# A change to a kernel

A Trainium2 kernel in Tile. Each change is traced through the code before it is run; then its result is given, and at the end why.

## The inputs

From the reference program:

~~~python
D_MODEL = 1024
BATCH = 1
SEQ = 128
DEPTH = 2
DEC_BATCH = 1
DEC_SEQ = 1024
PAST_LEN = 128
GRID_W = 64
RWKV_HEAD = 64
N_RWKV = 4
D_RWKV = N_RWKV * RWKV_HEAD
LORA_W = 64
LORA_A = 64
GN_EPS = 64e-5
MLA_HEADS = 8
MLA_NOPE = 64
MLA_ROPE = 32
MLA_V = 64
D_MLA = MLA_HEADS * MLA_V
Q_RANK = 256
KV_RANK = 128
ROPE_BASE = 10000.0
ROPE_PAIRS_AXIS = MLA_ROPE // 4
SOFTMAX_SCALE = (MLA_NOPE + MLA_ROPE) ** -0.5
Q_BLOCK = 128
LRU_BLOCKS = 4
LRU_BLOCK = 64
D_LRU = LRU_BLOCKS * LRU_BLOCK
CONV_W = 4
CONV_LEFT = 2
LRU_C = 8.0
IN_SIZES = (D_RWKV, D_RWKV, D_RWKV, D_RWKV, Q_RANK, KV_RANK, MLA_ROPE, D_MLA, D_LRU, D_LRU)
D_IN = sum(IN_SIZES)
D_MIX = D_RWKV + D_MLA + D_LRU
ALPHA = (2 * DEPTH) ** 0.25
OUT_INIT = (8 * DEPTH) ** -0.25
LN_EPS = 1e-5
kernel_name = "hybrid_rwkv7_mla_rglru_diffusion_step"
~~~

The reference program's inputs, by name, type and shape:

~~~text
x_prompt: float32 [1, 128, 1024]
x_sample: float32 [1, 1024, 1024]
state_rwkv: float32 [1, 2, 2, 4, 64, 64]
cache_mla_ckv: float32 [1, 2, 128, 128]
cache_mla_krope: float32 [1, 2, 128, 32]
state_lru: float32 [1, 2, 2, 256]
c: float32 [1, 1024]
c_ctx: float32 [1024]
w_mod: float32 [2, 1024, 3072]
b_mod: float32 [2, 3072]
w_in: float32 [2, 1024, 2464]
rw_w0: float32 [2, 2, 256]
rw_w1: float32 [2, 2, 1024, 64]
rw_w2: float32 [2, 2, 64, 256]
rw_a0: float32 [2, 2, 256]
rw_a1: float32 [2, 2, 1024, 64]
rw_a2: float32 [2, 2, 64, 256]
rw_kk: float32 [2, 256]
rw_ka: float32 [2, 256]
rw_rk: float32 [2, 4, 64]
rw_lnx_g: float32 [2, 256]
rw_lnx_b: float32 [2, 256]
mla_qnorm: float32 [2, 256]
mla_wuq: float32 [2, 256, 768]
mla_kvnorm: float32 [2, 128]
mla_wukv: float32 [2, 128, 1024]
lru_conv_w: float32 [2, 4, 256]
lru_conv_b: float32 [2, 256]
lru_wa: float32 [2, 2, 4, 64, 64]
lru_ba: float32 [2, 2, 256]
lru_wx: float32 [2, 2, 4, 64, 64]
lru_bx: float32 [2, 2, 256]
lru_lambda: float32 [2, 2, 256]
w_out: float32 [2, 1024, 1024]
ln_g: float32 [2, 1024]
ln_b: float32 [2, 1024]
~~~

## The kernel

This version passes the check below. Parts that the changes do not touch are left out, as marked.

~~~python
import math
from contextlib import ExitStack
import numpy as np
import concourse.bass as bass
import concourse.tile as tile
from concourse import bass_utils, mybir
from concourse._compat import with_exitstack
F32 = mybir.dt.float32
F32R = mybir.dt.float32r
AF = mybir.ActivationFunctionType
ALU = mybir.AluOpType
AX = mybir.AxisListType
ADD, SUB, MUL, POW, MAX = ALU.add, ALU.subtract, ALU.mult, ALU.pow, ALU.max
L = 2
D = 1024
NS = 1024
NP = 128
NT = NS + NP
NTILE = NT // 128
KT = D // 128
# ... lines 21 to 23 left out
H = 8
# ... lines 25 to 28 left out
SM_SCALE = 96 ** -0.5
LWS = -0.5 * math.exp(-0.5)
NKS = 128 + NS
CQ_AT = 4
ORDER = (2,3,8,0,1,4,5,6,7)
PROMPT_AT = ((0, 0), (9, 4))
XW = 1154
V_BM, V_W0, V_A0, V_KK, V_KA, V_RK, V_QN, V_KVN = 0, 24, 28, 32, 34, 36, 38, 40
# ... lines 37 to 42 stand in the diff
                  wukv_in, lruw_in, wout_in, st_in, ckvc_in, krc_in,
                  x_out, st_out, ckv_out, kr_out, lru_out, dbg=None, layers=L):
    nc = tc.nc
    dbg = dbg or {}
    PS = bass.MemoryType.PSUM
    cp = ctx.enter_context(tc.tile_pool(name="cp", bufs=1))
    sb = ctx.enter_context(tc.tile_pool(name="sb", bufs=1))
    dr = ctx.enter_context(tc.tile_pool(name="dr", bufs=1, space=bass.MemoryType.DRAM))
    pp = ctx.enter_context(tc.tile_pool(name="pp", bufs=1, space=PS))
    BUFS = {"t": 10, "rw2": 8, "q": 6, "pe": 4, "ls": 2, "ep": 2, "kp": 5, "mxb": 1, "sm": 6, "smr": 2, "abz": 2}
    WORDS = {"t": 3072, "rw2": 516, "ep": 256}
    uid = [0]
    def T(tag, shape, dt=F32, bufs=None):
        uid[0] += 1
        return sb.tile(shape, dt, name=f"{tag}_{uid[0]}", tag=tag, bufs=bufs or BUFS[tag])
    def shaped(v, shape):
        names = "abcdefg"[:len(shape) - 1]
        if len(names) == 1:
            return v
        return v.rearrange(f"p ({' '.join(names)}) -> p {' '.join(names)}", **dict(zip(names[:-1], shape[1:-1])))
    def W(tag, shape, dt=F32):
        n = int(np.prod(shape[1:]))
        return shaped(T(tag, [128, WORDS.get(tag, 512)], dt)[: shape[0], :n], shape)
    def cut(t, at, shape):
        return shaped(t[: shape[0], at:at + int(np.prod(shape[1:]))], shape)
    PB = {"a": 2, "b": 2, "pv": 1, "cx": 1, "rw": 2}
    def P(tag="a"):
        uid[0] += 1
        return pp.tile([128, 512], F32, name=f"ps_{tag}_{uid[0]}", tag=tag, bufs=PB[tag])
    dma = nc.sync.dma_start
    mm = nc.tensor.matmul
    act = nc.scalar.activation
    vtt, vts, vstt = nc.vector.tensor_tensor, nc.vector.tensor_scalar, nc.vector.scalar_tensor_tensor
    gtt = nc.gpsimd.tensor_tensor
    def tap(name, ap, idx=None):
        if name in dbg:
            dma(dbg[name] if idx is None else dbg[name][idx], ap)
# ... lines 80 to 92 left out
    two = cp.tile([128, 64], F32, name="two")
    nc.vector.memset(two, 2.0)
    def rsqrt(out, in_, n, eps, tag="sm"):
        t = T(tag, [128, 16])
        nc.vector.tensor_scalar(t[:, :n], in_, float(eps), None, op0=ADD)
        gtt(out, t[:, :n], nhalf.to_broadcast([128, n]), op=POW)
# ... lines 99 to 102 left out
    ct = T("sm", [128, 16])
    act(ct, cT.rearrange("p a b -> p (a b)"), AF.Tanh, scale=0.5)
    vstt(ct, ct, 1.0, cT.rearrange("p a b -> p (a b)"), ADD, MUL)
    nc.vector.tensor_scalar(cS[:, :, 0:2], ct.rearrange("p (a b) -> p b a", a=2), 0.5, None, op0=MUL)
    def dram(shape, name, bufs=1):
        uid[0] += 1
        return dr.tile(shape, F32, name=f"{name}_{uid[0]}", tag=name, bufs=bufs)
    x1_d = dram([NT, D], "x1_d")
    def mm3(ps, pairs):
        n = len(pairs)
        for i_, (ah, al, bh, bl) in enumerate(pairs):
            mm(ps, lhsT=ah, rhs=bh, start=i_ == 0, stop=False)
            mm(ps, lhsT=ah, rhs=bl, start=False, stop=False)
            mm(ps, lhsT=al, rhs=bh, start=False, stop=i_ == n - 1)
    def load_split(dst_h, dst_l, src):
        n = src.shape[2]
        for o in range(0, n, 128):
            m = min(128, n - o)
            for k in range(0, KT, 4):
                raw = W("kp", [128, 4, m])
                dma(raw, src[:, k:k + 4, o:o + m])
                nc.scalar.copy(dst_h[:, k:k + 4, o:o + m], raw)
                vtt(dst_l[:, k:k + 4, o:o + m], raw, dst_h[:, k:k + 4, o:o + m], op=SUB)
    def adaln_begin(l):
        vec = sb.tile([128, NV], F32, name=f"vec{l}", tag="vec", bufs=2)
        dma(vec, vec_in[l])
        modT = sb.tile([128, 16, 2], F32, name=f"modT{l}", tag="modT", bufs=2)
        return vec, modT, dram([2, D], "grow_d", 2)
    def adaln(l, ada, n0, n1, tag, half_=None, pt=None):
        vec, modT, gate_row = ada
        cw = 256 if tag == "t" else 128
        kw = KT if tag == "t" else 4
        for n in range(n0, n1):
            for o in range(0, 256, cw) if half_ is None else [128 * half_]:
                wm = [W(tag, [128, kw, cw]) for _ in range(KT // kw)]
                for i, w in enumerate(wm):
                    dma(w, wmod_in[l, n, :, kw * i:kw * i + kw, o:o + cw])
                ps = P(pt or "a")
                for k in range(KT):
                    g = k % 4
                    mm(ps[32 * g:32 * g + 32, :cw], lhsT=cS[:, k, :], rhs=wm[k // kw][:, k % kw, :], start=k < 4, stop=k >= 4)
                row = W("ep", [128, cw])
                nc.vector.tensor_copy(row, ps[:, :cw])
                pm = P(pt or "rw")
                nj = cw // 128
                if n < 8:
                    m0 = 2 * n + o // 128
                    for j in range(nj):
                        mm(pm[:, 2 * j:2 * j + 2], lhsT=row[:, 128 * j:128 * j + 128], rhs=sel, start=True, stop=True)
                    vtt(modT[:, m0:m0 + nj, :], pm[:, 0:2 * nj].rearrange("p (j s) -> p j s", s=2),
                        vec[:, V_BM + m0:V_BM + m0 + nj, None].to_broadcast([128, nj, 2]), op=ADD)
                else:
                    mm(pm[0:2, :cw], lhsT=sel, rhs=row, start=True, stop=True)
                    gr = W("ep", [128, cw])
                    nc.vector.tensor_copy(gr[0:2], pm[0:2, :cw])
                    dma(gate_row[:, 256 * (n - 8) + o:256 * (n - 8) + o + cw], gr[0:2])
        if n1 == 8 and half_ != 0:
            nc.vector.tensor_scalar(modT[:, 8:16, :], modT[:, 8:16, :], 1.0, None, op0=ADD)
    def first_weights(l):
        wh, wl = W("t", [128, KT, 288], F32R), W("t", [128, KT, 288], F32R)
        load_split(wh, wl, wtk_in[l, :, :, 0:288])
        return wh, wl
    ada = adaln_begin(0)
    adaln(0, ada, 0, 8, "t")
    w1 = first_weights(0)
    for l in range(layers):
# ... lines 169 to 172 left out
        hv = sb.tile([128, 24], F32, name=f"hv{l}", tag="hv", bufs=2)
# ... lines 174 to 178 left out
        nc.vector.tensor_scalar(omk, kah, -1.0, 1.0, op0=MUL, op1=ADD)
        sp = sb.tile([128, 24], F32, name=f"sp{l}", tag="sp", bufs=2)
        lam = vec[:, V_LAM:V_LAM + 4]
        y_, z_, z2, p_, m4sp = (sp[:, 4 * i:4 * i + 4] for i in range(5))
        nc.vector.tensor_scalar(p_, lam, -1.0, None, op0=MUL)
        vtt(y_, lam, p_, op=ALU.min)
        act(y_, y_, AF.Exp)
        nc.vector.tensor_scalar(z_, y_, 2.0, None, op0=ADD)
        nc.vector.reciprocal(z_, z_)
        vtt(z_, z_, y_, op=MUL)
        vtt(z2, z_, z_, op=MUL)
        nc.vector.memset(m4sp, 1.0 / 17.0)
        for n_ in (15, 13, 11, 9, 7, 5, 3, 1):
            vtt(m4sp, m4sp, z2, op=MUL)
            nc.vector.tensor_scalar(m4sp, m4sp, 1.0 / n_, None, op0=ADD)
        vtt(m4sp, m4sp, z_, op=MUL)
        nc.vector.tensor_scalar(p_, p_, 0.0, -4.0, op0=MAX, op1=MUL)
        vstt(m4sp, m4sp, -8.0, p_, MUL, ADD)
        Ub = {}
        xs_ = {}
        def load_x(i):
            xs_[i] = [W("rw2", [128, 512]) for _ in range(2)]
            for j in range(2):
                dma(xs_[i][j], (x_in if l == 0 else x1_d)[128 * i:128 * i + 128, 512 * j:512 * j + 512])
        def make_u(i):
            b, bt = divmod(i, 3)
# ... lines 205 to 207 left out
            st = T("sm", [128, 16])
# ... lines 209 to 214 left out
            cs = slice(128 * bt, 128 * bt + 128)
# ... lines 216 to 246 left out
        def u_tile(i):
            h_, l_ = Ub[i // 3]
            cs = slice(128 * (i % 3), 128 * (i % 3) + 128)
# ... lines 250 to 254 left out
        for n_, i in enumerate(ORDER):
# ... lines 256 to 318 left out
        for i in range(NTILE):
# ... lines 320 to 340 left out
            for j in range(2):
                h_, l_ = (t_[:, 128 * bt:128 * bt + 128] for t_ in cqs[b % 2][j])
# ... lines 343 to 365 left out
        def lru_piece(f, p):
# ... lines 367 to 371 left out
            st = lru[f]
# ... lines 373 to 375 left out
            for e in range(2):
# ... lines 377 to 381 left out
                tr, a_, q_ = W("rw2", [128, n]), W("rw2", [128, n]), W("rw2", [128, n])
# ... lines 383 to 413 left out
        ada_todo = [(l, ada, n, h_) for n in range(8, 12) for h_ in range(2)] if l == 0 else []
# ... lines 415 to 422 left out
        for n_, t in enumerate(order):
# ... lines 424 to 429 left out
            for j in range(NBLK):
                ps = P("a")
                bs = slice(BLK * j, BLK * j + BLK)
                cs = slice(6 * j, 6 * j + 6)
# ... lines 434 to 466 left out
            if t == FT_R + 1:
# ... lines 468 to 472 left out
                inv = T("smr", [128, 36])
# ... lines 474 to 481 left out
                for f in range(2):
                    for jj in range(NBLK):
                        ib = W("rw2", [128, 3, 128])
                        for eo in range(2):
                            src = inv_d[3 * jj:3 * jj + 3, f, eo, :]
# ... lines 487 to 494 left out
            ada_todo = ada_todo[1:] if n_ >= 0 else ada_todo
# ... lines 496 to 511 left out
        kt = [shaped(t_[:, 0:2 * NKS].bitcast(F32R), [128, 2, NKS]) for t_ in ktT]
        def val(i):
            return V0[:, i, :] if i < 6 else V1[:, 512 * (i - 6):512 * (i - 5)] if i < 9 else Vp
        for i in range(10):
            ps = P("a")
            ks = slice(128 * i, 128 * i + 128)
            mm3(ps, [(ckvh[:, ks], ckvl[:, ks], wv[0], wv[1])])
            nc.scalar.copy(val(i), ps)
        ktp = [t_[:, 2 * NKS:2 * NKS + 512].bitcast(F32R) for t_ in ktT]
# ... lines 521 to 523 left out
        for n_, (k_, n) in enumerate(ktz):
# ... lines 525 to 529 left out
        for o, n, src in ((0, 128, krc_in[l]), (128, 512, krT_d[:, 128:640]), (640, 512, krT_d[:, 640:1152]), (NKS, 128, krT_d[:, NKS:NKS + 128])):
            raw = W("pe", [128, 512])
            dma(raw[64:96, :n], src)
            for b in range(2):
# ... lines 534 to 538 left out
                nc.scalar.copy(dh, rr)
                vtt(dl, rr, dh, op=SUB)
        w2 = sb.tile([128, 2, 256], F32, name=f"w2_{l}", tag="w2", bufs=1)
        dma(w2, w2_in[l])
        lnx = sb.tile([128, 2, 2, 64], F32, name=f"lnx{l}", tag="lnx", bufs=1)
        for eo in range(2):
# ... lines 545 to 547 left out
        sets = [T("t", [128, 3072]) for _ in range(3)]
        s3, s4, s5 = (T("t", [128, 3072]) for _ in range(3))
        wsets = []
        for i in range(3):
            wsets.append(dict(
                ezr=cut(sets[i], 0, [128, 2, 2, 2, 2, 2, 64]),
                bkt=cut(sets[i], 2048, [128, 2, 2, 2, 2, 64]),
                abr=cut(s3, 1024 * i, [128, 2, 2, 2, 64]),
                tt=cut(s3, 1024 * i + 512, [128, 2, 2, 2, 64])))
# ... lines 557 to 559 left out
        svs = [cut(s5, 256 + 512 * i, [128, 2, 2, 2, 64]) for i in range(2)]
        U8 = [128, 2, 4, 64]
        Of, Bd, BdT, HT = cut(s5, 1280, U8), cut(V1, 1536, U8), cut(V1, 2048, U8), cut(V1, 2560, U8)
# ... lines 563 to 567 left out
        fl3 = lambda t: t.rearrange("p a b c -> p (a b c)")
        flat = lambda t: t.rearrange("p a b -> p (a b)")
        def prep_window(w, fc, bc):
            w.update(fc=fc, bc=bc)
            ezr, bkt, abr = w["ezr"], w["bkt"], w["abr"]
            abz = w["abz"] = W("abz", [128, 2, 2, 2, 64])
# ... lines 574 to 577 left out
            S8 = [128, 2, 2, 2, 64]
            tw, ta = W("rw2", S8), W("rw2", S8)
            for d in range(2):
                pl = P("rw")
                plv = pl.rearrange("p (a s f t) -> p a s f t", a=2, s=2, f=2)
                rows = slice(64 * d, 64 * d + 64)
# ... lines 584 to 592 stand in the diff
            f8 = lambda t: t.rearrange("p d s f t -> p (d s f) t")
            lw_, Lc = tw, W("rw2", S8)
            nc.vector.tensor_scalar(fl(lw_), fl(tw), LWS, LWS, op0=MUL, op1=ADD)
            nc.vector.tensor_tensor_scan(f2(Lc)[:, 0], rst, f2(lw_)[:, 0], 0.0, op0=MUL, op1=ADD)
            nc.vector.tensor_tensor_scan(f2(Lc)[:, 1, ::-1], rst, f2(lw_)[:, 1, ::-1], 0.0, op0=MUL, op1=ADD)
            eLx, eL, eLm = W("rw2", S8), lw_, Lc
            gtt(fl(eLx), fl(Lc), fl(lw_), op=SUB)
            act(fl(eLx), fl(eLx), AF.Exp)
            act(fl(eL), fl(Lc), AF.Exp)
            act(fl(eLm), fl(Lc), AF.Exp, scale=-1.0)
            wc = w["wc"] = T("wc", [128, 2, 2, 2], bufs=4)
# ... lines 604 to 606 left out
            kx = W("rw2", S8)
            for f in range(2):
                act(f4(kx)[:, :, f, :], f4(ta)[:, :, f, :], AF.Identity, scale=kah[:, f:f + 1], bias=omk[:, f:f + 1])
            vtt(f4(kx), f4(kx), k4, op=MUL)
            t1 = ta
            vstt(t1.rearrange("p d s f t -> p (d s) (f t)"), t1.rearrange("p d s f t -> p (d s) (f t)"), 1.0,
                 nkk4.rearrange("p a f t -> p a (f t)"), ADD, MUL)
            bk8 = bk.rearrange("p d s f o t -> p (d s f) o t")
            vstt(bk8[:, :, 1, :], f8(t1), -0.5, f8(eLm), MUL, MUL)
            for eo in range(2):
                R_ = slice(64 * eo, 64 * eo + 64)
                ez = ezr[R_, eo].rearrange("p d s f z t -> p (d s) f z t")
                vtt(ez[:, :, :, 0, :], nkk4[R_], f4(eLx)[R_], op=MUL)
                gtt(ez[:, :, :, 1, :], r4[R_], f4(eL)[R_], op=MUL)
                vtt(bk8[R_, :, 2 - 2 * eo, :], f8(kx)[R_], f8(eLm)[R_], op=MUL)
            bkf = bk.rearrange("p d s f o t -> p d s f (o t)")
            for s in range(2):
                for eo in range(2):
                    pa = P("rw")
                    R_ = slice(64 * eo, 64 * eo + 64)
                    K_ = slice(64 * (1 - eo), 64 * (1 - eo) + 64)
                    o = 64 * (1 - eo)
                    pav = pa.rearrange("p (d f c) -> p d f c", d=2, f=2)
                    for d in range(2):
# ... lines 631 to 636 stand in the diff
                    nc.scalar.copy(abz[R_, :, s], pav[R_, :, :, 0:64])
                    nc.scalar.copy(abr[R_, :, s], pav[R_, :, :, 64:128])
            for d in range(2):
                v_ = abr[:, d].rearrange("p s f t -> p (s f) t")
                gtt(v_, v_, mask[:, d, None, 64:128].to_broadcast([128, 4, 64]), op=MUL)
            for eo in range(2):
                pb = P("rw")
                pbv = pb.rearrange("p (d s f k) -> p d s f k", d=2, s=2, f=2)
                R_ = slice(64 * eo, 64 * eo + 64)
                o = 64 * (1 - eo)
                for d in range(2):
# ... lines 648 to 653 stand in the diff
            for d in range(2):
                for eo in range(2):
                    R_ = slice(64 * eo, 64 * eo + 64)
                    dst = N_d[d, 0, eo, 0:64, :]
                    dma(bass.AP(tensor=dst.tensor, offset=dst.offset, ap=[[64, 64], [2 * 4160, 4], [1, 64]]),
                        abz[R_, d].rearrange("p s f t -> p (s f) t"))
                    gtt(Of[R_, d].rearrange("p a (b c) -> p a b c", b=4), abz[R_, d].rearrange("p s f (b c) -> p (s f) b c", b=4),
                        omask[R_, d, None, :, None].to_broadcast([64, 4, 4, 16]), op=MUL)
            for d in range(2):
                src = N_d[d, 0, 0, 0:1, 0:1]
                dma(U_[96 * d:96 * d + 32], bass.AP(tensor=src.tensor, offset=src.offset, ap=[[1040, 32], [64, 16], [1, 16]]))
# ... lines 665 to 667 left out
            for t in range(15, 0, -1):
# ... lines 669 to 671 left out
                vtt(X[0:64, 0:t, t:16], X[0:64, 0:t, t:16], tv, op=ADD)
            nc.scalar.copy(XO[0:32], X[0:32])
            nc.vector.tensor_copy(flat(XO)[32:64], flat(X)[32:64, ::-1])
            nc.scalar.copy(XO[64:96], X[0:32].rearrange("p a b -> p b a"))
            nc.vector.tensor_copy(XO[96:128], X[32:64, ::-1, ::-1].rearrange("p a b -> p b a"))
            X_d = dram([2, 2, 4, 2, 64, 16], "X_d", 2)
            dma(X_d.rearrange("o d a e i j -> (o d a e i j)").rearrange("(p x) -> p x", p=128), flat(XO))
            for o in (1, 0):
                for eo in range(2):
                    dma(Bdc[64 * eo:64 * eo + 64, o], X_d[o, :, :, eo].rearrange("d a i j -> i (d a) j"))
# ... lines 682 to 687 stand in the diff
                for d in range(2):
                    for a in range(4):
                        for eo in range(2):
# ... lines 691 to 701 stand in the diff
            for d, c in ((0, w["fc"][s]), (1, w["bc"][s])):
                for eo in range(2):
                    dma(sv[half_(1 - eo), eo, d], v_d[64 * c:64 * c + 64, eo])
        def set_state(st, ST):
            sv = st[2]
            nc.scalar.copy(sv[0:64, 0], ST[0:64])
            nc.scalar.copy(sv[64:128, 1], ST[64:128])
# ... lines 709 to 715 stand in the diff
            v4 = lambda t: t.rearrange("p (d f v) -> p d f v", d=2, f=2)
            pR, pY = v4(pX[:, 0:256]), v4(pX[:, 256:512])
            if s:
                pR, pY = pY, pR
            pS, pN = pR, pY
# ... lines 721 to 755 stand in the diff
            dma(y, yr_d[0, c0:c0 + n].rearrange("c p f -> p c f"))
            dma(y1, yr_d[1, c0:c0 + n].rearrange("c p f -> p c f"))
            vtt(y, y, y1, op=ADD)
            st = T("gst", [128, 8, 6], bufs=1)
            mv = T("gmv", [128, 8, 2], bufs=1)
            rs = T("smr", [128, 16])
            yv = y.rearrange("p c (f v) -> p (c f) v", f=2)
            for i_ in range(g):
                nc.vector.bn_stats(st[:, i_], yv[:, i_])
            for i_ in range(g):
                nc.vector.bn_aggr(mv[:, i_], st[:, i_:i_ + 1])
            rsqrt(rs[:, 0:g], mv[:, 0:g, 1], g, GN_EPS, "smr")
            for i_ in range(g):
                vts(yv[:, i_], yv[:, i_], mv[:, i_, 0:1], rs[:, i_:i_ + 1], op0=SUB, op1=MUL)
            y4 = y.rearrange("p c (f v) -> p c f v", f=2)
            vtt(y4, y4, lnx[:, 0, None].to_broadcast([128, n, 2, 64]), op=MUL)
            gtt(y4, y4, lnx[:, 1, None].to_broadcast([128, n, 2, 64]), op=ADD)
            vt = W("rw2", [128, n, 128])
            for eo in range(2):
                dma(vt[64 * eo:64 * eo + 64], v_d[64 * c0:64 * (c0 + n), eo].rearrange("(c t) f v -> t c (f v)", t=64))
# ... lines 776 to 786 stand in the diff
                    R_ = slice(64 * eo, 64 * eo + 64)
                    vtt(gt[R_], ptv[0:64, 0:n, eo], gt[R_], op=MUL)
                dma(yT_d[c0 // 2:(c0 + n) // 2, :, f, :].rearrange("i p t -> p i t"),
                    gt.rearrange("p c t -> p (c t)").rearrange("p (i t) -> p i t", t=128))
        wins = [((16, 17), (17, 16))] + [((2 * i, 2 * i + 1), (15 - 2 * i, 14 - 2 * i)) for i in range(8)]
        STp = new_state()
# ... lines 793 to 830 stand in the diff
            b = h % 2
            hs = slice(64 * h, 64 * h + 64)
# ... lines 833 to 838 stand in the diff
        def prompt_keys(g):
            ps = P("a")
# ... lines 841 to 846 stand in the diff
        for pair in qs_:
            for t_ in pair:
                nc.gpsimd.memset(t_[96:128].bitcast(F32), 0.0)
        def prep_unit(u):
            h, q0 = u["h"], u["q0"]
            qh, qo = qs_[u["i"] % 3]
            ql = qo[0:96].bitcast(F32)
            for d_, r0, n in ((qn_d, 0, 64), (qr_d, 64, 32)):
                if q0 < NS:
                    dma(ql[r0:r0 + n], d_[n * h:n * h + n, q0:q0 + 512])
                else:
                    dma(ql[r0:r0 + n].rearrange("p (h t) -> p h t", h=4), d_[n * h:n * (h + 4), q0:].rearrange("(h p) t -> p h t", h=4))
            nc.scalar.copy(qh[0:96], ql)
            gtt(qo[0:96], ql, qh[0:96], op=SUB)
            mx = T("sm", [128, 16])
            m1 = T("sm", [128, 16])
            if q0 < NS:
                for qt in range(4):
                    qc = qh[0:96, 128 * qt:128 * qt + 128]
# ... lines 866 to 871 stand in the diff
                    nc.vector.tensor_copy(mx[:, qt:qt + 1], sc[:, 511:512])
                ps = P("b")
# ... lines 874 to 879 stand in the diff
                ps = P("b")
# ... lines 881 to 935 stand in the diff
                for e in range(2):
# ... lines 937 to 943 stand in the diff
                    i0 = (q0 + 256 * e) // 128
                    dma(yT_d[i0:i0 + 2, r0:r0 + 64, 2 + h // 2, :].rearrange("i p t -> p i t"),
                        gm[64 * e:64 * e + 64].rearrange("p (i t) -> p i t", t=128))
            else:
                dma(yT_d[NTILE - 1, :, 2 + h // 2:4 + h // 2, :], gm.rearrange("p (f t) -> p f t", f=2))
        us = [dict(h=h, q0=q0) for h in range(H) for q0 in (0, 512)]
        for at, h in PROMPT_AT:
# ... lines 951 to 975 stand in the diff
                    tt_ = W("pe", [128, 4, 128])
                    dma(tt_, yT_d[i, :, 4 * j:4 * j + 4])
                    dma(dbg["yT"][l, i, :, 4 * j:4 * j + 4], tt_)
        wo_h = [W("t", [128, 3, D], F32R) for _ in range(3)]
        wo_l = [W("t", [128, 3, D], F32R) for _ in range(3)]
        for k in range(KT):
            for j in range(2):
                raw = W("kp", [128, 512])
                js = slice(512 * j, 512 * j + 512)
                dma(raw, wout_in[l, 128 * k:128 * k + 128, js])
                nc.scalar.copy(wo_h[k // 3][:, k % 3, js], raw)
# ... lines 987 to 992 left out
        for s in range(2):
            dma(gb[:, s], gate_row[s:s + 1].to_broadcast([128, D]))
            gtt(gb[:, s], gb[:, s], lgb[:, 2], op=ADD)
        if l + 1 < layers:
            w1 = first_weights(l + 1)
        for i in ORDER:
            s = 0 if i < NS // 128 else 1
            yh, yl = [], []
            for j in range(2):
                yr = W("pe", [128, 4, 128])
                dma(yr, yT_d[i, :, 4 * j:4 * j + 4])
                h_, l_ = W("q", [128, 4, 128], F32R), W("kp", [128, 4, 128], F32R)
                nc.scalar.copy(h_, yr)
                gtt(l_, yr, h_, op=SUB)
                yh.append(h_)
                yl.append(l_)
            st = T("sm", [128, 16])
            zt = []
            for j in range(2):
                js = slice(512 * j, 512 * j + 512)
                xt = W("rw2", [128, 512])
                dma(xt, (x_in if l == 0 else x1_d)[128 * i:128 * i + 128, js])
                ps = P("a")
                mm3(ps, [(yh[k // 4][:, k % 4], yl[k // 4][:, k % 4], wo_h[k // 3][:, k % 3, js], wo_l[k // 3][:, k % 3, js]) for k in range(KT)])
                z = W("rw2", [128, 512])
                vtt(z, ps, gb[:, s, js], op=MUL)
                vstt(z, xt, ALPHA, z, MUL, ADD)
# ... lines 1020 to 1031 left out
def _consts():
# ... lines 1033 to 1046 left out
    inv = (np.float32(10000.0) ** (-np.arange(8, dtype=np.float32) / np.float32(8))).astype(np.float32)
    row = np.repeat(np.arange(NS // 64), 64).astype(np.float32)
# ... lines 1049 to 1059 left out
def _layout(x_prompt, x_sample, state_rwkv, cache_mla_ckv, cache_mla_krope, state_lru, c, c_ctx,
# ... lines 1061 to 1063 left out
    A = np.asarray
    C = np.ascontiguousarray
# ... lines 1066 to 1075 left out
    kp = lambda w: w.reshape(w.shape[:-2] + (KT, 128, w.shape[-1])).swapaxes(-3, -2)
# ... lines 1077 to 1097 left out
    st = A(state_rwkv)[0].reshape(L, 2, 2, 2, 64, 64)
    st = C(st.transpose(0, 3, 5, 1, 2, 4).reshape(L, 128, 2, 2, 64))
# ... lines 1100 to 1110 left out
_OUTS = [(NT, D), (L, 128, 2, 2, 64), (L, 128, 128), (L, 128, 32), (L, 128, 4)]
def kernel(**inputs):
# ... lines 1113 to 1115 left out
    for name, a in zip(_NAMES, _layout(**inputs)):
        arrays[f"in_{name}_dram"] = a
        args.append(nc.dram_tensor(f"in_{name}_dram", a.shape, mybir.dt.from_np(a.dtype), kind="ExternalInput").ap())
    for i, shape in enumerate(_OUTS):
        args.append(nc.dram_tensor(f"out_{i}_dram", shape, F32, kind="ExternalOutput").ap())
# ... lines 1121 to 1123 left out
    x, st, ckv, kr, lru = (np.asarray(r.results[0][f"out_{i}_dram"]) for i in range(len(_OUTS)))
    st = st.reshape(L, 2, 64, 2, 2, 64).transpose(0, 3, 4, 1, 5, 2).reshape(1, L, 2, 4, 64, 64)
    lru = lru.reshape(L, 128, 2, 2).transpose(0, 2, 3, 1).reshape(1, L, 2, 256)
    return (x[NS:][None], x[:NS][None], np.ascontiguousarray(st), ckv[None], kr[None], np.ascontiguousarray(lru))
~~~

## The check

Each version is built for the chip and then run in the instruction-level simulator with its race detector on. The run must end, and the outputs must be finite and agree with the reference within bounds. A version can fail by a data race, a semaphore race, a deadlock, NaN or inf, wrong values, a read of memory that it has not written, or a refusal by the build. The simulator fills memory that was never written with NaN and refuses most reads of bytes that still belong to an earlier tile. Tile gives a tile its slot at its first write; tiles of one tag take their slots in the order in which the code first writes them, while other ready work may be reordered; a deadlock over slots is found when the kernel is built.

## Change 1, to the kernel above

~~~diff
--- before.py
+++ after.py
@@ -37,6 +37,28 @@
 V_CW, V_CB, V_BA, V_BX, V_LAM, V_H0, NV = 41, 49, 51, 55, 59, 63, 67
 C_ID, C_MASK, C_RST, C_SEL, C_HALF, C_KCOS, C_KSIN, C_OM, C_BM, NC_ = 0, 128, 384, 640, 642, 644, 788, 932, 940, 944
 FT_LW, FT_LA, FT_K, FT_R, FT_G, FT_XL, FT_GL, FT_GM, NFT = 0, 1, 2, 4, 6, 8, 10, 12, 16
+LAT_PREP, LAT_INV, LAT_C1, LAT_C2, LAT_C3, LAT_MAX = 14.0, 22.0, 1.0, 0.9, 1.8, 1.5
+def interleave(streams):
+    now, ready = 0.0, {i: 0.0 for i in range(len(streams))}
+    while ready:
+        blocked = set()
+        while ready:
+            can = [i for i in ready if i not in blocked]
+            go = [i for i in can if ready[i] <= now]
+            if not go:
+                now = min(ready[i] for i in can)
+                continue
+            try:
+                r = next(streams[go[0]])
+            except StopIteration:
+                del ready[go[0]]
+                continue
+            if r is None:
+                blocked.add(go[0])
+                continue
+            now += r[0]
+            ready[go[0]] = now + r[1]
+            break
 @with_exitstack
 def hybrid_kernel(ctx: ExitStack, tc: tile.TileContext, x_in, cT_in, kc_in, rope_in, vec_in,
                   bgate_in, lnx_in, lngb_in, kvrow_in, wmod_in, wft_in, wtk_in, w2_in, wuq_in,
@@ -584,9 +606,11 @@
                 for a in range(2):
                     for f in range(2):
                         mm(plv[:, a, :, f, :], lhsT=w2[rows, a, 128 * f:128 * f + 128], rhs=hid[rows, :, a, :], start=True, stop=True)
+                yield 0.86, 0.0
                 for f in range(2):
                     act(tw[:, d, :, f, :], plv[:, 0, :, f, :], AF.Tanh, bias=hv[:, 2 * d + f:2 * d + f + 1], scale=0.5)
                     act(ta[:, d, :, f, :], plv[:, 1, :, f, :], AF.Tanh, bias=hv[:, 4 + 2 * d + f:5 + 2 * d + f], scale=0.5)
+            yield 0.0, LAT_PREP
             fl = lambda t: t.rearrange("p d s f t -> p (d s f t)")
             f2 = lambda t: t.rearrange("p d s f t -> p d (s f t)")
             f4 = lambda t: t.rearrange("p d s f t -> p (d s) f t")
@@ -631,6 +655,7 @@
                         for f in range(2):
                             mm(pav[:, d, f, :], lhsT=bkf[R_, d, s, f, o:o + 128], rhs=ezr[R_, eo, d, s, f].rearrange("p z t -> p (z t)"),
                                start=True, stop=True)
+                    yield 0.86, 0.6
                     for d in range(2):
                         vtt(ezr[K_, eo, d, s].rearrange("p f z t -> p f (z t)"), pav[K_, d],
                             mask[K_, d, None, :].to_broadcast([64, 2, 128]), op=MUL)
@@ -648,6 +673,7 @@
                     for s in range(2):
                         for f in range(2):
                             nc.tensor.transpose(pbv[:, d, s, f, :], bkf[R_, d, s, f, o:o + 128], ident[R_, R_])
+                yield 0.86, 0.5
                 nc.scalar.copy(bkt[:, eo], pbv)
         def invert(w):
             abz, tt = w["abz"], w["tt"]
@@ -682,6 +708,7 @@
             for o, t_, ttt in ((1, BdT, vtt), (0, Bd, gtt)):
                 ttt(t_.rearrange("p d a (b j) -> p (d a) b j", b=4), Bdc[:, o, :, None, :].to_broadcast([128, 8, 4, 16]),
                     bmask[:, None, :, None].to_broadcast([128, 8, 4, 16]), op=MUL)
+            yield 0.0, LAT_INV
             def product(lhsT, rhs):
                 ps = P("rw")
                 pv_ = ps.rearrange("p (d a t) -> p d a t", d=2, a=4)
@@ -691,11 +718,14 @@
                             R_ = slice(64 * eo, 64 * eo + 64)
                             mm(pv_[R_, d, a], lhsT=lhsT[R_, d, a], rhs=rhs[R_, d, a], start=True, stop=True)
                 return pv_
-            nc.scalar.copy(HT, product(Of, BdT))
+            p_ = product(Of, BdT)
+            yield 1.7, 1.1
+            nc.scalar.copy(HT, p_)
             Y1, Y2 = Of, BdT
-            vtt(fl3(Y1), fl3(product(HT, Bd)), fl3(Bd), op=ADD)
-            vtt(fl3(Y2), fl3(product(HT, Y1)), fl3(Bd), op=ADD)
-            vtt(tt.rearrange("p d s f t -> p (d s f t)"), fl3(product(HT, Y2)), fl3(Bd), op=ADD)
+            for src, dst in ((Bd, fl3(Y1)), (Y1, fl3(Y2)), (Y2, tt.rearrange("p d s f t -> p (d s f t)"))):
+                p_ = product(HT, src)
+                yield 1.7, 1.1
+                vtt(dst, fl3(p_), fl3(Bd), op=ADD)
         half_ = lambda eo: slice(64 * eo, 64 * eo + 64)
         def load_v(st):
             w, s, sv = st
@@ -709,7 +739,7 @@
         def new_state():
             return T("st", [128, 2, 2, 64], bufs=3)
         pX = P("cx")
-        def chain(st, ST, nxt):
+        def chain(st, ST, nxt, out):
             w, s, sv = st
             ezr, bkt, abr, tt = w["ezr"], w["bkt"], w["abr"], w["tt"]
             units = [(d, f) for d in range(2) for f in range(2)]
@@ -721,35 +751,38 @@
             for d, f in units:
                 for eo in range(2):
                     mm(pR[half_(eo), d, f, :], lhsT=ezr[:, eo, d, s, f, 0, :], rhs=sv[:, eo, d, f, :], start=True, stop=True)
-            rs = T("rs", [128, 2, 2, 64], bufs=1)
-            nc.vector.tensor_copy(rs, pR)
             for d, f in units:
                 for eo in range(2):
                     mm(pY[half_(eo), d, f, :], lhsT=ezr[:, eo, d, s, f, 1, :], rhs=sv[:, eo, d, f, :], start=True, stop=True)
+            yield 1.7, LAT_C1
+            rs = T("rs", [128, 2, 2, 64], bufs=1)
+            nc.vector.tensor_copy(rs, pR)
             ys = T("ys", [128, 2, 2, 64], bufs=2)
             nc.scalar.copy(ys, pY)
             for d, f in units:
                 for eo in range(2):
                     h_ = half_(eo)
                     mm(pS[h_, d, f, :], lhsT=tt[h_, d, s, f, :], rhs=rs[h_, d, f, :], start=True, stop=True)
+            yield 0.86, LAT_C2
             nc.vector.tensor_copy(sv[0:64, 0], pS[0:64])
             nc.scalar.copy(sv[64:128, 1], pS[64:128])
             for d, f in units:
                 for eo in range(2):
                     mm(pN[half_(eo), d, f, :], lhsT=bkt[:, eo, d, s, f, :], rhs=sv[:, eo, d, f, :], start=True, stop=True)
+            for d, f in units:
+                for eo in range(2):
+                    h_ = half_(eo)
+                    mm(pR[h_, d, f, :], lhsT=abr[h_, d, s, f, :], rhs=sv[h_, eo, d, f, :], start=True, stop=True)
+            yield 1.7, LAT_C3
             SN = new_state()
             vtt(SN, pN, ST, op=ADD)
             vtt(SN, SN, w["wc"][:, :, s, :, None].to_broadcast([128, 2, 2, 64]), op=MUL)
             if nxt is not None:
                 set_state(nxt, SN)
-            for d, f in units:
-                for eo in range(2):
-                    h_ = half_(eo)
-                    mm(pR[h_, d, f, :], lhsT=abr[h_, d, s, f, :], rhs=sv[h_, eo, d, f, :], start=True, stop=True)
             vtt(ys, pR, ys, op=ADD)
             for d, c in ((0, w["fc"][s]), (1, w["bc"][s])):
                 dma(yr_d[d, c], ys[:, d].rearrange("p f v -> p (f v)"))
-            return SN
+            out.append(SN)
         def group_norm(c0, n):
             g = 2 * n
             y, y1 = W("rw2", [128, n, 128]), W("rw2", [128, n, 128])
@@ -776,11 +809,13 @@
             vt8 = vt.rearrange("p c (f v) -> p (c f) v", f=2)
             gtt(vt8, vt8, bon[:, c0:c0 + n].rearrange("p c f -> p (c f)")[:, :, None].to_broadcast([128, g, 64]), op=MUL)
             vtt(yv, yv, vt8, op=ADD)
+            yield 0.0, 16.0
             for f in range(2):
                 pt = P("rw")
                 ptv = pt.rearrange("p (c e t) -> p c e t", c=4, e=2)
                 for c in range(n):
                     nc.tensor.transpose(pt[0:64, 128 * c:128 * c + 128], y4[:, c, f], ident)
+                yield 0.45, 1.0
                 gt = W("rw2", [128, n, 64])
                 dma(gt.rearrange("p c t -> p (c t)"), gate_d[f, :, 64 * c0:64 * (c0 + n)])
                 for eo in range(2):
@@ -793,38 +828,47 @@
         nc.vector.memset(STp, 0.0)
         STs = new_state()
         dma(STs, st_in[l])
-        def prep(i):
-            prep_window(wsets[i % 3], *wins[i])
-        prep(0)
-        steps = {0: (wsets[0], 0, svs[0])}
-        load_v(steps[0])
-        set_state(steps[0], STp)
-        invert(wsets[0])
-        prep(1)
-        for i in range(9):
-            for s in range(2):
-                q = 2 * i + s
+        done = dict(prep=0, inv=0, chain=0, unit=0, mprep=0)
+        def prep_stream():
+            for i in range(9):
+                while done["chain"] < i - 2:
+                    yield None
+                yield from prep_window(wsets[i % 3], *wins[i])
+                done["prep"] += 1
+        def invert_stream():
+            for i in range(9):
+                while done["prep"] <= i:
+                    yield None
+                yield from invert(wsets[i % 3])
+                done["inv"] += 1
+        def chain_stream():
+            out = [STp]
+            st = None
+            for q in range(18):
+                i, s = divmod(q, 2)
+                while done["inv"] <= i or done["prep"] <= min(i + 1, 8):
+                    yield None
+                if st is None:
+                    st = (wsets[0], 0, svs[0])
+                    load_v(st)
+                    set_state(st, STp)
                 nxt = None
                 if q < 17:
-                    nxt = steps[q + 1] = (wsets[(q + 1) // 2 % 3], (q + 1) % 2, svs[(q + 1) % 2])
+                    nxt = (wsets[(q + 1) // 2 % 3], (q + 1) % 2, svs[(q + 1) % 2])
                     load_v(nxt)
-                if i == 0:
-                    STp = chain(steps[q], STp, nxt if s == 0 else None)
-                    if s == 1:
-                        dma(st_out[l], STp)
-                        set_state(nxt, STs)
-                else:
-                    STs = chain(steps[q], STs, nxt)
-            if i + 2 < 9:
-                prep(i + 2)
-            if i + 1 < 9:
-                invert(wsets[(i + 1) % 3])
-            if i == 6:
-                group_norm(16, 2)
-                group_norm(4, 4)
-                group_norm(8, 4)
-        group_norm(0, 4)
-        group_norm(12, 4)
+                yield from chain(st, out[-1], None if q == 1 else nxt, out)
+                if q == 1:
+                    dma(st_out[l], out[-1])
+                    set_state(nxt, STs)
+                    out.append(STs)
+                st = nxt
+                if s == 1:
+                    done["chain"] += 1
+        def norm_stream():
+            for c0, n, w in ((16, 2, 1), (4, 4, 7), (8, 4, 7), (0, 4, 9), (12, 4, 9)):
+                while done["chain"] < w:
+                    yield None
+                yield from group_norm(c0, n)
         if dbg.get("stop") == "rwkv":
             continue
         def keys(h):
@@ -833,6 +877,7 @@
             for o in range(0, NKS, 384):
                 ps = P("a")
                 mm3(ps[0:64, :384], [(wk_h[:, hs], wk_l[:, hs], ckvh[:, o:o + 384], ckvl[:, o:o + 384])])
+                yield 0.49, 0.3
                 dh, dl = (kt[b][0:64, e, o:o + 384] for e in range(2))
                 nc.scalar.copy(dh, ps[0:64, :384])
                 vtt(dl, ps[0:64, :384], dh, op=SUB)
@@ -841,6 +886,7 @@
             for j in range(4):
                 hs = slice(64 * (4 * g + j), 64 * (4 * g + j) + 64)
                 mm3(ps[0:64, 128 * j:128 * j + 128], [(wk_h[:, hs], wk_l[:, hs], ckvh[:, NKS:], ckvl[:, NKS:])])
+            yield 1.3, 1.6
             nc.scalar.copy(ktp[0][0:64], ps[0:64])
             vtt(ktp[1][0:64], ps[0:64], ktp[0][0:64], op=SUB)
         qs_ = [(W("q", [128, 512], F32R), W("q", [128, 512], F32R)) for _ in range(3)]
@@ -866,6 +912,7 @@
                     p0, p1 = P("b"), P("b")
                     mm(p1, lhsT=qc, rhs=kt[h % 2][0:96, 0, 512:1024], start=True, stop=True)
                     mm(p0, lhsT=qc, rhs=kt[h % 2][0:96, 0, 0:512], start=True, stop=True)
+                    yield 0.43, LAT_MAX
                     sc = W("mxb", [128, 512])
                     nc.scalar.copy(sc, p1)
                     nc.vector.tensor_tensor_scan(sc, p0, sc, -3e38, op0=MAX, op1=MAX)
@@ -874,6 +921,7 @@
                 for qt in range(4):
                     cs = slice(128 * qt, 128 * qt + 128)
                     mm(ps[:, cs], lhsT=qh[0:96, cs], rhs=kt[h % 2][0:96, 0, 1024:NKS], start=True, stop=True)
+                yield 0.43, 1.2
                 nc.vector.tensor_reduce(mx[:, 4:8], ps.rearrange("p (a b) -> p a b", a=4), axis=AX.X, op=MAX)
                 vtt(m1[:, 0:4], mx[:, 0:4], mx[:, 4:8], op=MAX)
             else:
@@ -881,55 +929,64 @@
                 for qt in range(4):
                     cs = slice(128 * qt, 128 * qt + 128)
                     mm(ps[:, cs], lhsT=qh[0:96, cs], rhs=ktp[0][0:96, cs], start=True, stop=True)
+                yield 0.43, 1.0
                 nc.vector.tensor_reduce(m1[:, 0:4], ps.rearrange("p (a b) -> p a b", a=4), axis=AX.X, op=MAX)
             nqt = 4
             pt = P("b")
             nc.tensor.transpose(pt[0:nqt, 0:128], m1[:, 0:nqt], ident)
+            yield 0.1, 0.5
             mr = T("mr", [128, 128], F32R, bufs=2)
             nc.scalar.mul(mr[0:nqt], pt[0:nqt, 0:128], -1.0)
             for qt in range(nqt):
                 dma(qh[96:97, 128 * qt:128 * qt + 128].bitcast(F32), mr[qt:qt + 1].bitcast(F32))
             u["qh"], u["qo"] = qh, qo
-        def attend(u):
+        def scores(u, j):
             h, q0, qh, qo = (u[n] for n in ("h", "q0", "qh", "qo"))
             smp = q0 < NS
-            nkt = NKS // 128 if smp else 1
-            if smp:
-                parts = [(256 * e, 64 * e, 0, 256) for e in range(2)]
+            ks = slice(128 * j, 128 * j + 128)
+            ps = P("a")
+            for cs in [slice(0, 512)] if smp else [slice(128 * q_, 128 * q_ + 128) for q_ in range(4)]:
+                kh, kl = (kt[h % 2][:, e, ks] if smp else ktp[e][:, cs] for e in range(2))
+                mm3(ps[:, cs], [(kh, kl, qh[:, cs], qo[:, cs])])
+            yield 0.65, 0.0
+            pe = u["pe", j] = W("pe", [128, 512])
+            act(pe, ps, AF.Exp, scale=SM_SCALE)
+        def weigh(u, j):
+            h, smp = u["h"], u["q0"] < NS
+            if j == 0:
+                u["parts"] = [(256 * e, 64 * e, 0, 256) for e in range(2)] if smp else \
+                    [(128 * j_, 64 * (j_ % 2), 128 * (j_ // 2), 128) for j_ in range(4)]
+                u["pv"] = P("pv")
+            pv, pe = u["pv"], u["pe", j]
+            for t0, r, c, n in u["parts"]:
+                hh = h if smp else h + t0 // 128
+                mm(pv[r:r + 64, c:c + n], lhsT=val(j if smp else 9)[:, 64 * hh:64 * hh + 64], rhs=pe[:, t0:t0 + n],
+                   start=j == 0, stop=j == u["n"] - 1)
+            yield 0.48, 0.0
+            if j == 0:
+                u["ls"] = pe
             else:
-                parts = [(128 * j, 64 * (j % 2), 128 * (j // 2), 128) for j in range(4)]
-            pv = P("pv")
-            ls = None
-            for j in range(nkt):
-                ks = slice(128 * j, 128 * j + 128)
-                ps = P("a")
-                for cs in [slice(0, 512)] if smp else [slice(128 * q_, 128 * q_ + 128) for q_ in range(4)]:
-                    kh, kl = (kt[h % 2][:, e, ks] if smp else ktp[e][:, cs] for e in range(2))
-                    mm3(ps[:, cs], [(kh, kl, qh[:, cs], qo[:, cs])])
-                pe = W("pe", [128, 512])
-                act(pe, ps, AF.Exp, scale=SM_SCALE)
-                for t0, r, c, n in parts:
-                    hh = h if smp else h + t0 // 128
-                    mm(pv[r:r + 64, c:c + n], lhsT=val(j if smp else 9)[:, 64 * hh:64 * hh + 64], rhs=pe[:, t0:t0 + n],
-                       start=j == 0, stop=j == nkt - 1)
-                if ls is None:
-                    ls = pe
-                else:
-                    sum_ = W("ls", [128, 512]) if j == 1 else ls
-                    gtt(sum_, ls, pe, op=ADD)
-                    ls = sum_
-            o_ = W("ep", [128, 256])
-            nc.scalar.copy(o_, pv[:, 0:256])
+                sum_ = W("ls", [128, 512]) if j == 1 else u["ls"]
+                gtt(sum_, u["ls"], pe, op=ADD)
+                u["ls"] = sum_
+            if j == u["n"] - 1:
+                u["o"] = W("ep", [128, 256])
+                nc.scalar.copy(u["o"], pv[:, 0:256])
+        def finish(u):
+            h, q0 = u["h"], u["q0"]
+            smp = q0 < NS
             pl = P("b")
             for qt in range(4):
-                mm(pl[:, qt:qt + 1], lhsT=ls[:, 128 * qt:128 * qt + 128], rhs=two[:, 0:1], start=True, stop=True)
+                mm(pl[:, qt:qt + 1], lhsT=u["ls"][:, 128 * qt:128 * qt + 128], rhs=two[:, 0:1], start=True, stop=True)
+            yield 0.86, 1.0
             rl = T("sm", [128, 16])
             nc.vector.reciprocal(rl[:, 0:4], pl[:, 0:4])
             pr = P("b")
-            for t0, r, c, n in parts:
+            for t0, r, c, n in u["parts"]:
                 for o in range(0, n, 128):
                     qt = (t0 + o) // 128
                     mm(pr[r:r + 64, c + o:c + o + 128], lhsT=rl[:, qt:qt + 1].to_broadcast([128, 64]), rhs=ident, start=True, stop=True)
+            yield 0.53, 0.0
             gm = W("ep", [128, 256])
             r0 = 64 * (h % 2)
             if smp:
@@ -937,7 +994,7 @@
                     dma(gm[64 * e:64 * e + 64], gate_d[4 + h // 2, r0:r0 + 64, q0 + 256 * e:q0 + 256 * e + 256])
             else:
                 dma(gm.rearrange("p (f t) -> p f t", f=2), gate_d[4 + h // 2:6 + h // 2, :, NS:].rearrange("f p t -> p f t"))
-            gtt(gm, gm, o_, op=MUL)
+            gtt(gm, gm, u["o"], op=MUL)
             vtt(gm, pr[:, 0:256], gm, op=MUL)
             if smp:
                 for e in range(2):
@@ -951,25 +1008,44 @@
             us.insert(at, dict(h=h, q0=NS))
         for i, u in enumerate(us):
             u["i"] = i
-        def prepare(i):
-            u = us[i]
-            if u["q0"] == 0:
-                keys(u["h"])
-            elif u["q0"] == NS:
-                prompt_keys(u["h"] // 4)
-            prep_unit(u)
-        prepare(0)
-        prepare(1)
-        for i, u in enumerate(us):
-            if i + 2 < len(us):
-                prepare(i + 2)
-            k_ = len(ada_todo) // (len(us) - i) + (len(ada_todo) % (len(us) - i) > 0)
-            todo, ada_todo = ada_todo[:k_], ada_todo[k_:]
-            for l_, a_, n, h_ in todo[:1]:
-                adaln(l_, a_, n, n + 1, "kp", h_, "pv")
-            attend(u)
-            for l_, a_, n, h_ in todo[1:]:
-                adaln(l_, a_, n, n + 1, "kp", h_, "pv")
+            u["n"] = NKS // 128 if u["q0"] < NS else 1
+        def mprep_stream():
+            for i, u in enumerate(us):
+                while done["unit"] < i - 2:
+                    yield None
+                if u["q0"] == 0:
+                    yield from keys(u["h"])
+                elif u["q0"] == NS:
+                    yield from prompt_keys(u["h"] // 4)
+                yield from prep_unit(u)
+                done["mprep"] += 1
+        def attend_stream(todo):
+            tiles = [(u, j) for u in us for j in range(u["n"])]
+            late = []
+            for n_ in range(len(tiles) + 2):
+                if n_ < len(tiles):
+                    u, j = tiles[n_]
+                    while done["mprep"] <= u["i"]:
+                        yield None
+                    yield from scores(u, j)
+                for g in [g for at_, g in late if at_ == n_]:
+                    yield from g
+                if n_ >= 2:
+                    u, j = tiles[n_ - 2]
+                    yield from weigh(u, j)
+                    if j == u["n"] - 1:
+                        done["unit"] += 1
+                        late.append((min(n_ + 3, len(tiles) + 1), finish(u)) if n_ < len(tiles) + 1 else (n_, finish(u)))
+                        k_ = -(-len(todo) // (len(us) - u["i"]))
+                        for l_, a_, n, h_ in todo[:k_]:
+                            adaln(l_, a_, n, n + 1, "kp", h_, "pv")
+                            yield 1.5, 0.0
+                        todo = todo[k_:]
+            for at_, g in late:
+                yield from g
+        streams = [chain_stream(), invert_stream(), prep_stream(), norm_stream(), mprep_stream(), attend_stream(ada_todo)]
+        with tc.manual_schedule(engines={nc.tensor.engine}):
+            interleave(streams)
         if "yT" in dbg:
             for i in range(NTILE):
                 for j in range(2):
~~~

### Trace

1. The diff, hunk by hunk.
- Constants and `interleave`: a build-time round-robin over six generators.
- `prep_window`: yields after writes to `pl`, `pa`, `pb` (PSUM tag "rw", 2 banks).
- `invert`: a yield before the products and one after each; each product's "rw" bank is read after its yield.
- `chain`: reorders the matmuls inside `pX` (tag "cx") and appends `SN` to `out`.
- `group_norm`: yields before the transposes and between them and their reads ("rw", SBUF "rw2").
- Driver: the `done` counters and four streams replace the explicit loop.
- `keys`, `prompt_keys`, `prep_unit`: yields while holding "a" or "b" banks.
- `attend` is split into `scores`, `weigh`, `finish`; this moves the lifetimes of "pe", "ls", "ep", "pv", "sm".
- Driver of attention: weigh lags scores by two tiles, finish lags by three more; PE order is fixed by `manual_schedule`.

2. `interleave`: can all streams be blocked, making `min` take an empty list? `prep` i needs `done["chain"] >= i-2`. `chain` window i needs `inv > i` and `prep > min(i+1, 8)`. Prep 0, 1, 2 run freely, chain 0 needs prep 0 and 1, prep 3 needs one chained window. At the end, chain 8 needs prep 8 only, and prep 8 needs six chained windows. `mprep` i needs `unit >= i-2` and attend needs `mprep > i`, so units 0 to 2 start freely. Progress is always possible for some stream.

3. "rw", two banks, three streams: can prep, invert and norm each hold one across a yield? Yes, so a third matmul may wait for a read emitted later. The reads of `pl`, `pa`, `pv_` and `pt` run on ACT or DVE, and each depends on matmuls already issued. `act(tw[...], plv[...])` needs an "rw2" slot: prep holds at most `tw, ta, Lc, eLx, kx` (5), and norm holds `y` across its yields, while `y1` and `vt` have all their accesses emitted before `yield 0.0, 16.0`. Eight slots cover that.

4. "abz", two slots: prep i writes the slot of window i-2, whose readers sit at the front of `invert(i-2)`. That front, the `N_d` DMA and the `Of` product, is emitted before `yield 0.0, LAT_INV`, and invert stands ahead of prep in `streams`. For window 2 this means invert(0)'s front, emitted as soon as `done["prep"]` is 1. No cycle appears here.

5. `chain`: does moving the `abr` matmuls into `pR` destroy data? `pS` is `pR`; both copies `sv[...] <- pS` are emitted before the `abr` matmuls, and `rs` is copied before `pS` is written. `ys` copies `pY` before `pN` overwrites it. The matmuls into `pR` read the `sv` just copied, and `set_state(nxt, SN)` writes the other `svs` entry. Values survive.

6. K buffers: `keys(h)` overwrites `kt[h % 2]`. The unit list is 0 = prompt h 0, 1..8 = h0 to h3 in halves, 9 = prompt h 4, 10.. = h4 on. `keys(2)` at i=5 waits for three finished units (0, 1, 2), the last of which is h0's second half. `keys(3)` at 7 waits for units up to 4, h1's second half. `qs_[i % 3]` likewise follows unit i-3.

7. "pe", four slots, around a prompt tile n: `u["ls"] = pe` holds pe(n) until finish at step n+5. At `scores(n+4)`, pe(n), pe(n+1) (next unit's j=0, also `ls`), pe(n+2) and pe(n+3) are all live. The exp of n+4 therefore waits for the `gtt` in `weigh(n+2)`, emitted later. That weigh needs pe(n+2) and PE, and the exp is on ACT, which is not in `manual_schedule`. After it, pe(n+1) and pe(n+2) are free. So it is a stall, not a cycle.

8. "ep", two slots (`"ep": 2`): who holds one, and for how long? `u["o"] = W("ep", [128, 256])` is written in the last `weigh` of a unit and last read in `finish` by `gtt(gm, gm, u["o"], op=MUL)`. `finish` itself takes another: `gm = W("ep", [128, 256])`, first written by the gate DMA. The old code copied `o_` and then took `gm` within one `attend`, so two slots sufficed.

9. Ordinary transition, nine tiles per unit: last weigh at step s writes o, finish runs at s+3, the next o comes at s+9. Between them `adaln` takes `row`, and then `gr` once `row`'s matmul is done. One o plus one temporary fits in two slots. Unit 0 (one tile) to unit 1 also fits: o at step 2, finish at 5, next o at step 11.

10. Transition from unit 8 to unit 9, the second prompt unit, with `u["n"]` = 1. Tile numbers: unit 0 has tile 0, units 1..8 have tiles 1..72, unit 9 has tile 73, unit 10 starts at 74.
- Step 74: `weigh` of tile 72 ends unit 8; o(8) is written, slot A; finish(8) is appended for step 77.
- Step 75: `weigh` of tile 73 is both j=0 and the last; o(9) is written, slot B; finish(9) is set for step 78.
- Step 77: finish(8) runs; its `gm` needs an "ep" slot.

At that point A is released only after `gtt(gm, gm, u["o"])` of finish(8), which reads the `gm` that has no slot. B is released only in finish(9), whose own `gm` is the next tile of the tag and must be first written after finish(8)'s.

11. Could some other order escape? First writes of a tag follow the code, so o(9) comes before gm(8) whatever else is reordered. The `min(n_ + 3, len(tiles) + 1)` clamp concerns only the end (146 tiles). No `adaln` is involved: with eight jobs and `k_` = 1 per unit, they are spent by unit 7. Both `W("ep")` calls fall back on `BUFS["ep"]`, with no `bufs` override. The cycle holds in layer 0 and does not depend on timing estimates.

12. Remaining places: "pv" has one bank; o is copied before `adaln` or the next unit's j=0 takes it. "ls" has two; the old sum is read in finish at s+3, while the next unit's first `W("ls")` takes the second slot. "b" has two banks, shared by mprep and finish, with readers off PE.

13. Weighing: no wrong order of values was found. The slot cycle on "ep" at unit 8 to unit 9 is certain on every schedule and is met while the kernel is built. The forecast is a deadlock over slots.

Verdict before the run: it deadlocks (chance of passing: 4 in 100).

### Result

The version deadlocked.

~~~text
DeadlockException: Deadlock detected!
Tile ep_1440_9194 (needed by I-9195, InstTensorCopy from kernel.py::167) is waiting for a slot of tag 'ep' of pool 'sb' (bufs=2); all of that tag's slots are held by ep_1413_9066, ep_1436_9179.
Tile kp_1568_9711 (needed by I-9713, InstDMACopy from kernel.py::161) is waiting for a slot of tag 'kp' of pool 'sb' (bufs=5); all of that tag's slots are held by kp_1518_9529, kp_1519_9530, kp_1567_9710, kp_681_3985, kp_682_3986.
If the tiles on a line above must be live at the same time, raise bufs= for their tag or give some of them another tag.
  line 1197, in kernel: with tile.TileContext(nc, schedule_with_timeline_sim=True) as tc:
~~~

## Trying a fix

Step 10 found the pair: ep_1413 and ep_1436 fit o(8) and o(9). The message's first waiter, ep_1440, is the `row` of unit 9's `adaln`, four tiles after o(9). PE stops there before finish(8), so the `kp` line follows. finish(8) has to precede o(9).

~~~diff
--- before.py
+++ after.py
@@ -1036,5 +1036,5 @@
                     if j == u["n"] - 1:
                         done["unit"] += 1
-                        late.append((min(n_ + 3, len(tiles) + 1), finish(u)) if n_ < len(tiles) + 1 else (n_, finish(u)))
+                        late.append((min(n_ + (1 if us[u["i"] + 1]["n"] == 1 else 3), len(tiles) + 1), finish(u)) if n_ < len(tiles) + 1 else (n_, finish(u)))
                         k_ = -(-len(todo) // (len(us) - u["i"]))
                         for l_, a_, n, h_ in todo[:k_]:
~~~

finish(8) now comes at step 75, before `weigh` of tile 73. Its `gm` takes the slot left by unit 8's `adaln`, o(8) is released, and o(9) follows; the `row` after it takes the slot of `gm`. No memory is added, and every other unit keeps its lag. The index is read only while a next unit exists. A second fault hidden by the build failure, such as one over "rw" or "rw2", is the main risk. Chance of passing: 72 in 100.

The patched version passed the check.

The patched version passed; it was not run on a chip. The patch cures the fault for the check: finish(8) now comes before o(9), at the cost of two steps of unit 8's lag. "finish(8) has to precede o(9)" is too strong: by the code, a third "ep" slot would also break this cycle (not run). That unit 8's `adaln` takes a slot and leaves it to `gm` follows from the message: unit 9 still has a job, and the list only shrinks, so unit 8 had one too. The left-out lines that extend the job list are not seen.

## Why change 1 failed

Deciding rule, from message and code: a build deadlocks when all slots of a tag are held by tiles none of which can be released before the waiter gets a slot. The last reader of each `o` is in `finish`, and that `finish` first needs `gm`, a later tile of the same tag. The reported waiter is the `row` taken right after o(9): the code writes it before both `gm` tiles, so neither `o` can be released before it gets a slot.

Before the change, `o_` and `gm` lived inside one `attend`, with `adaln` before or after it, so at most one `o_` was live.

On a chip. The build stops while the instructions are being ordered, so no program exists and nothing reaches a chip.

On a chip. The build stops while the instructions are being ordered, so no program exists and nothing reaches a chip.

The trace in hindsight. The deadlock and the two held tiles were right, but the first waiter was not. Step 10 decided it, and its step numbers recount correctly.

Step 11 is false in one sentence: "No `adaln` is involved: with eight jobs and `k_` = 1 per unit, they are spent by unit 7." The refused instruction is `adaln`'s copy into `row`. The count covered only the printed list; left-out lines follow it, and the message shows that a job was still left at unit 9.

The `gm` cycle of step 10 also follows from the code, behind the reported one (not run alone); the patched version removes both by its order. The build's stop left steps 5 to 7 untested in the failing version; the patched version keeps the lines they judge and passed. Step 1's "round-robin" is also wrong: `interleave` takes `go[0]`, the first ready stream in list order, as step 4 assumes.

To carry over. When a rewrite postpones the code that frees a tile, count the tag's live tiles across the shortest unit, including every other user of that tag whose first write the code puts in the gap. Do not dismiss a user by a job count when lines that may extend the list are unseen.
